# A change to a kernel

A Trainium2 kernel in Tile. Each change is traced through the code before it is run; then its result is given, and at the end why.

## The inputs

From the reference program:

~~~python
D_MODEL = 1024
BATCH = 1
SEQ = 256
DEPTH = 1
EPS = 1e-6
NEG_INF = -1e30
FORCE_SCORE = 1e9
ROPE_THETA = 500000.0
Q_BLOCK = 128
A_HEADS = 8
A_KV_HEADS = 2
A_HEAD_DIM = 64
A_ROPE_DIM = A_HEAD_DIM // 4
CMP_LEN = 32
CMP_STRIDE = 16
CMP_HIDDEN = 256
SLC_LEN = 64
SLC_TOPK = 16
WINDOW = 512
A_WIDTH = A_HEADS * A_HEAD_DIM
A_KV_WIDTH = A_KV_HEADS * A_HEAD_DIM
B_HEADS = 8
Q_LORA = 256
KV_LORA = 128
B_NOPE = 64
B_ROPE = 32
B_V = 64
B_QK = B_NOPE + B_ROPE
B_WIDTH = B_HEADS * B_V
MIX_WIDTH = A_WIDTH + B_WIDTH
IN_SIZES = (A_WIDTH, A_KV_WIDTH, A_KV_WIDTH, A_KV_WIDTH, A_KV_WIDTH, A_KV_WIDTH, A_KV_WIDTH,
            3 * A_HEADS, Q_LORA, KV_LORA, B_ROPE)
IN_WIDTH = sum(IN_SIZES)
P_HEADS = 8
N_KEYS = 128
N_EXPERTS = N_KEYS * N_KEYS
P_KEY_DIM = 256
P_TOPK = 16
P_CHUNK = 128
kernel_name = 'hybrid_nsa_mla_peer_layer'
~~~

The reference program's inputs, by name, type and shape:

~~~text
x: float32 [1, 256, 1024]
positions: int32 [1, 256]
norm1_gain: float32 [1, 1024]
w_in: float32 [1, 1024, 1720]
nsa_q_gain: float32 [1, 64]
nsa_kc_gain: float32 [1, 64]
nsa_ks_gain: float32 [1, 64]
nsa_kw_gain: float32 [1, 64]
cmp_pos: float32 [1, 32, 64]
cmp_k_w1: float32 [1, 2048, 256]
cmp_k_w2: float32 [1, 256, 64]
cmp_v_w1: float32 [1, 2048, 256]
cmp_v_w2: float32 [1, 256, 64]
mla_q_lora_gain: float32 [1, 256]
mla_w_uq: float32 [1, 256, 768]
mla_kv_lora_gain: float32 [1, 128]
mla_w_ukv: float32 [1, 128, 1024]
mla_q_gain: float32 [1, 96]
mla_k_gain: float32 [1, 96]
out_gain_a: float32 [1, 512]
out_gain_b: float32 [1, 512]
w_out: float32 [1, 1024, 1024]
norm2_gain: float32 [1, 1024]
peer_w_q: float32 [1, 1024, 2048]
peer_sub_keys: float32 [1, 8, 2, 128, 128]
peer_u: float32 [1, 16384, 1024]
peer_v: float32 [1, 16384, 1024]
~~~

## The kernel

This version passes the check below. Parts that the changes do not touch are left out, as marked.

~~~python
import numpy as np
import concourse.bacc as _bacc
import concourse.bass as bass
import concourse.tile as tile
from concourse import mybir
from concourse.bass_utils import run_bass_kernel_spmd
F32 = mybir.dt.float32
F32R = mybir.dt.float32r
F16 = mybir.dt.float16
BF16 = mybir.dt.bfloat16
I32 = mybir.dt.int32
U32 = mybir.dt.uint32
AF = mybir.ActivationFunctionType
ALU = mybir.AluOpType
AX = mybir.AxisListType
PSUM = bass.MemoryType.PSUM
EPS = 1e-6
NEG = -1e30
LOWEST = -3e38
ROPE_THETA = 500000.0
GSCALE = 32768.0
MAGIC = 12582912.0
TWO_PI = 6.283185307179586
PI_DOWN = 3.1415925025939941
C_ID = 0
C_SEL = 128
C_BLK = 256
C_CMN = 264
C_CM1 = 296
C_INV = 328
C_IOTA = 344
C_TRI = 472
C_I16 = 600
C_ONE = 616
C_N = 617
P_G1 = 0
P_G2 = 8
P_OG = 16
P_QL = 24
P_KVL = 26
P_POS = 27
P_N = 43
R_Q = 0
R_KS = 64
R_KW = 128
R_KC = 192
R_BQ = 256
R_BK = 352
R_N = 448
WIN_GROUPS = (256, 184, 256, 256, 256, 256, 256)
def _constants():
    c = np.zeros((128, C_N), np.float32)
    p = np.arange(128)
    c[:, C_ID:C_ID + 128] = np.eye(128)
    for r in range(4):
        for g in range(2):
            for n in range(15):
                c[g * 32 + n, C_SEL + r * 32 + g * 16 + n] = 1.0
    for m in range(8):
        c[m * 16:(m + 1) * 16, C_BLK + m] = 1.0
    for tt in range(2):
        t = tt * 128 + p
        for n in range(16):
            ok = (16 * n + 31 <= t) if n < 15 else np.zeros(128, bool)
            c[:, C_CMN + tt * 16 + n] = np.where(ok, 0.0, NEG if n < 15 else LOWEST)
            c[:, C_CM1 + tt * 16 + n] = ok
    c[:, C_INV:C_INV + 16] = (ROPE_THETA ** (-np.arange(0, 32, 2) / 32)).astype(np.float32)
    c[:, C_IOTA:C_IOTA + 128] = np.arange(128)
    c[:, C_TRI:C_TRI + 128] = np.where(np.arange(128)[None, :] <= p[:, None], 0.0, NEG)
    c[:, C_I16:C_I16 + 16] = np.arange(16)
    c[:, C_ONE] = 1.0
    return c
def body(tc, nc, ap, dbg=None):
    V, A, T, G, S = nc.vector, nc.scalar, nc.tensor, nc.gpsimd, nc.sync
    def tap(name, src):
        if dbg and name in dbg:
            S.dma_start(out=ap["dbg_" + name], in_=src)
    from contextlib import ExitStack
    with ExitStack() as ctx:
        pool = lambda name, bufs, **k: ctx.enter_context(tc.tile_pool(name=name, bufs=bufs, **k))
        cst = pool("cst", 1)
        big = pool("big", 1)
        rawp = pool("raw", 3)
        ring = pool("ring", 2)
        sm = pool("sm", 2)
        ps = pool("ps", 6, space=PSUM)
        acc = pool("acc", 2, space=PSUM)
        def slot(i, name, dt=F32):
            return big.tile([128, 4096], dt, tag="b%d" % i, name=name)
        class Ring:
            def __init__(self, ap, size, n):
                self.ap, self.size, self.n, self.i = ap, size, n, 0
            def __call__(self, w=None):
                o = (self.i % self.n) * self.size
                self.i += 1
                return self.ap[:, o:o + (w or self.size)]
        def bank(name):
            return ps.tile([128, 512], F32, tag="ps", name=name)
        def raw(name):
            return rawp.tile([128, 2048], F32, tag="raw", name=name)
        def small(shape, name, dt=F32, bufs=None):
            return sm.tile(shape, dt, tag=name, name=name, bufs=bufs or 2)
        def mm3(out, ahi, alo, bhi, blo, start, stop):
            T.matmul(out, lhsT=ahi, rhs=bhi, start=start, stop=False)
            T.matmul(out, lhsT=ahi, rhs=blo, start=False, stop=False)
            T.matmul(out, lhsT=alo, rhs=bhi, start=False, stop=stop)
        def rsqrt(out, ss, n, p=128, m=1):
            x = small([128, 16], "rs_x")[:p, :m]
            y = small([128, 16], "rs_y")[:p, :m]
            t = small([128, 16], "rs_t")[:p, :m]
            V.tensor_scalar(x, ss, 1.0 / n, EPS, op0=ALU.mult, op1=ALU.add)
            V.tensor_scalar(y.bitcast(U32), x.bitcast(U32), 1, None, op0=ALU.logical_shift_right)
            V.tensor_scalar(y.bitcast(I32), y.bitcast(I32), -1.0, float(0x5F3759DF), op0=ALU.mult, op1=ALU.add)
            V.tensor_scalar(x, x, -0.5, None, op0=ALU.mult)
            for i in range(3):
                o = out if i == 2 else y
                V.tensor_tensor(t, y, y, op=ALU.mult)
                V.tensor_tensor(t, t, x, op=ALU.mult)
                V.scalar_tensor_tensor(o, t, 1.5, y, op0=ALU.add, op1=ALU.mult)
# ... lines 120 to 129 left out
        for tt in range(2):
            S.dma_start(out=x[:, tt, :], in_=ap["x"][tt * 128:(tt + 1) * 128, :])
        con = cst.tile([128, C_N], F32, name="con")
        A.dma_start(out=con, in_=ap["con"])
        pp = cst.tile([128, P_N], F32, name="pp")
        A.dma_start(out=pp, in_=ap["pp"])
        ident = con[:, C_ID:C_ID + 128]
        one = con[:, C_ONE:C_ONE + 1]
        posi = cst.tile([128, 3], I32, name="posi")
        G.memset(posi, 0)
        for tt in range(2):
            A.dma_start(out=posi[:, tt:tt + 1], in_=bass.AP(tensor=ap["pos"].tensor, offset=tt * 128, ap=[[1, 128], [1, 1]]))
        for g in range(2):
            A.dma_start(out=posi[g * 32:g * 32 + 15, 2:3], in_=bass.AP(tensor=ap["pos"].tensor, offset=31, ap=[[16, 15], [1, 1]]))
        offs = np.cumsum([0] + [8 * g for g in WIN_GROUPS])
        def split_pack(src, i, w, name):
            r = raw(name)[:, :8 * w]
            S.dma_start(out=r, in_=src)
            d = slot(i, name + "s", F32R)
            hi, lo = d[:, :8 * w], d[:, 2048:2048 + 8 * w]
            A.activation(out=hi, in_=r, func=AF.Copy)
            V.tensor_tensor(lo, r, hi.bitcast(F32), op=ALU.subtract)
            return (hi.rearrange("p (k n) -> p k n", k=8), lo.rearrange("p (k n) -> p k n", k=8))
        def win_pack(gi, i):
            return split_pack(ap["win"][:, offs[gi]:offs[gi + 1]], i, WIN_GROUPS[gi], "win%d" % gi)
        def transposed_split(src, gain_col, dst):
            for tt in range(2):
                for kk in range(2):
                    b = bank("tx")
                    for k in range(4):
                        c = kk * 4 + k
                        T.transpose(b[:, k * 128:(k + 1) * 128], src[:, tt, c * 128:(c + 1) * 128], ident)
                    f = r_tsf().rearrange("p (k n) -> p k n", k=4)
                    V.tensor_tensor(f, b.rearrange("p (k n) -> p k n", k=4),
                                    pp[:, gain_col + kk * 4:gain_col + kk * 4 + 4, None].broadcast_to((128, 4, 128)), op=ALU.mult)
                    h = dst[:, kk * 4:kk * 4 + 4, 0, tt * 128:(tt + 1) * 128]
                    A.activation(out=h, in_=f, func=AF.Copy)
                    V.tensor_tensor(dst[:, kk * 4:kk * 4 + 4, 1, tt * 128:(tt + 1) * 128], f, h.bitcast(F32), op=ALU.subtract)
        def norm_rows(src, name):
            ss = small([128, 2], name + "_ss")
            rs = small([128, 2], name + "_rs")
            xs = xs1.rearrange("p (t d) -> p t d", t=2)
            for tt in range(2):
                A.activation(out=xs[:, tt, :], in_=src[:, tt, :], func=AF.Square, accum_out=ss[:, tt:tt + 1])
            rsqrt(rs, ss, 1024.0, 128, 2)
            for tt in range(2):
                V.tensor_scalar(xs[:, tt, :], src[:, tt, :], rs[:, tt:tt + 1], None, op0=ALU.mult)
            return xs
        xnT = cst.tile([128, 8, 2, 256], F32R, name="xnT", tag="xT")
        xs = norm_rows(x, "n1")
        transposed_split(xs, P_G1, xnT)
        rope = cst.tile([128, 4, 48], F32, name="rope")
        posf = cst.tile([128, 3], F32, name="posf")
        V.tensor_copy(posf, posi)
        ang, kf, cosf, sinf = (rope[:, i, :] for i in range(4))
        for i in range(3):
            V.tensor_scalar(ang[:, i * 16:(i + 1) * 16], con[:, C_INV:C_INV + 16], posf[:, i:i + 1], None, op0=ALU.mult)
        V.tensor_scalar(kf, ang, 1.0 / TWO_PI, None, op0=ALU.mult)
        V.tensor_scalar(kf, kf, MAGIC, None, op0=ALU.add)
        V.tensor_scalar(kf, kf, MAGIC, None, op0=ALU.subtract)
        c1 = 6.28125
        c2 = float(np.float32(round((TWO_PI - c1) * 2 ** 20) / 2 ** 20))
# ... lines 192 to 195 left out
        A.activation(out=sinf, in_=ang, func=AF.Sin)
        V.scalar_tensor_tensor(kf, ang, -1.0, ang, op0=ALU.mult, op1=ALU.max)
        V.tensor_scalar(kf, kf, -1.0, TWO_PI / 4, op0=ALU.mult, op1=ALU.add)
        A.activation(out=cosf, in_=kf, func=AF.Sin)
        V.tensor_scalar(ang, sinf, -1.0, None, op0=ALU.mult)
        nsin = ang
        def rotate(X, H, half, col, step, p=128, dst=None):
            cv = cosf[:p, col * 16:(col + 1) * 16:step][:, None, None, :].broadcast_to((p, H, 2, half))
            sv = sinf[:p, col * 16:(col + 1) * 16:step][:, None, :].broadcast_to((p, H, half))
            nv = nsin[:p, col * 16:(col + 1) * 16:step][:, None, :].broadcast_to((p, H, half))
            t1 = r_rt1(H * 2 * half)[:p].rearrange("p (h a f) -> p h a f", h=H, a=2)
            t2 = r_rt2(H * 2 * half)[:p].rearrange("p (h a f) -> p h a f", h=H, a=2)
            Xv = X.rearrange("p h (a f) -> p h a f", a=2)
            D = Xv if dst is None else dst.rearrange("p h (a f) -> p h a f", a=2)
            V.tensor_tensor(t1, Xv, cv, op=ALU.mult)
            V.tensor_tensor(t2[:, :, 0, :], Xv[:, :, 1, :], nv, op=ALU.mult)
            V.tensor_tensor(t2[:, :, 1, :], Xv[:, :, 0, :], sv, op=ALU.mult)
            V.tensor_tensor(D, t1, t2, op=ALU.add)
# ... lines 214 to 221 left out
        A.dma_start(out=wsm[:, 0:2560], in_=ap["wu"])
        rows = ap["rows"].tensor
        A.dma_start(out=gA[:, 0:8, :], in_=bass.AP(tensor=rows, offset=R_Q, ap=[[0, 128], [0, 8], [1, 64]]))
        A.dma_start(out=gA[:, 8:10, :], in_=bass.AP(tensor=rows, offset=R_KS, ap=[[0, 128], [0, 2], [1, 64]]))
        A.dma_start(out=gA[:, 10:12, :], in_=bass.AP(tensor=rows, offset=R_KW, ap=[[0, 128], [0, 2], [1, 64]]))
        A.dma_start(out=gB, in_=bass.AP(tensor=rows, offset=R_KC, ap=[[0, 128], [1, 256]]))
        A.dma_start(out=w2, in_=ap["w2"])
        V.tensor_scalar(gA[:, 0:8, :], gA[:, 0:8, :], 0.125, None, op0=ALU.mult)
        V.tensor_scalar(gB[:, 64:160], gB[:, 64:160], float(np.float32(96 ** -0.5)), None, op0=ALU.mult)
        gKC, gBQ, gBK = gB[:, 0:64], gB[:, 64:160], gB[:, 160:256]
        tri = cst.tile([128, 2, 128], BF16, name="tri")
        V.tensor_copy(tri[:, 0, :], con[:, C_TRI:C_TRI + 128])
        V.tensor_copy(tri[:, 1, :], ident)
        trim, idb = tri[:, 0, :], tri[:, 1, :]
        scrB = slot(7, "scrB")
        cqT = scrB[:, 3072:3584].rearrange("p (k t) -> p k t", k=2)
        ckvT = scrB[:, 3584:3840]
# ... lines 239 to 242 left out
        for tt in range(2):
# ... lines 244 to 263 left out
            V.reciprocal(gate[:, tt, :], gate[:, tt, :])
            bt = bank("lowT")
            for k in range(3):
                T.transpose(bt[:, k * 128:(k + 1) * 128], cqn[tt][:, k * 128:(k + 1) * 128], ident)
            for k in range(2):
                V.tensor_scalar(cqT[:, k, tt * 128:(tt + 1) * 128], bt[:, k * 128:(k + 1) * 128], pp[:, P_QL + k:P_QL + k + 1], None, op0=ALU.mult)
            V.tensor_scalar(ckvT[:, tt * 128:(tt + 1) * 128], bt[:, 256:384], pp[:, P_KVL:P_KVL + 1], None, op0=ALU.mult)
        hi1, lo1 = win_pack(2, 2)
        cm = slot(6, "cm")
        kT2 = cm[:, 0:1024].rearrange("p (v g t) -> p v g t", v=2, g=2)
        blk = cm[:, 1024:3072].rearrange("p (v c g n) -> p v c g n", v=2, c=16, g=2)
        b = bank("kvT")
        for v in range(2):
            for k in range(8):
                mm3(b[:, v * 256:(v + 1) * 256], hi1[:, k, v * 128:(v + 1) * 128], lo1[:, k, v * 128:(v + 1) * 128],
                    xnT[:, k, 0, :], xnT[:, k, 1, :], k == 0, k == 7)
        G.memset(cm[:, 1024:3072], 0.0)
        bv = b.rearrange("p (v t) -> p v t", v=2)
        for g in range(2):
            A.activation(out=kT2[0:64, :, g, :], in_=bv[g * 64:(g + 1) * 64, :, :], func=AF.Copy)
# ... lines 284 to 297 left out
        vB = ring.tile([128, 1024], F32, tag="hi", name="vB").rearrange("p (t n) -> p t n", t=2)
# ... lines 299 to 302 left out
        for tt in range(2):
# ... lines 304 to 347 left out
        for tt in range(2):
# ... lines 349 to 362 left out
            for r in range(4):
                T.transpose(bt[:, r * 128:(r + 1) * 128], qa[:, 2 * r:2 * r + 2, :], ident)
            A.activation(out=qTa[:, :, tsl], in_=bt.rearrange("p (r t) -> p r t", r=4), func=AF.Copy)
            bt = bank("aT2")
            for r in range(2):
                T.transpose(bt[:, r * 128:(r + 1) * 128], qa[:, 8 + 2 * r:10 + 2 * r, :], ident)
            A.activation(out=kTa[:, :, tsl], in_=bt[:, :256].rearrange("p (r t) -> p r t", r=2), func=AF.Copy)
        bh = bank("hid")
        for v in range(2):
            w1v = []
            for ch in range(2):
                w1 = raw("w1")
                S.dma_start(out=w1, in_=ap["w1"][v][:, ch * 2048:(ch + 1) * 2048])
                w1v.append(w1.rearrange("p (c m) -> p c m", c=8))
            for half in range(2):
                o = bh[:, (v * 2 + half) * 64:(v * 2 + half + 1) * 64]
                for c in range(16):
                    T.matmul(o, lhsT=w1v[c // 8][:, c % 8, half * 128:(half + 1) * 128], rhs=blk[:, v, c, :, :], start=(c == 0), stop=(c == 15))
        hg = cm[:, 3072:3328].rearrange("p (v f n) -> p v f n", v=2, f=2)
        A.activation(out=hg, in_=bh[:, :256].rearrange("p (v f n) -> p v f n", v=2, f=2), func=AF.Gelu_apprx_tanh)
        b2 = bank("cmp2")
        for v in range(2):
            for half in range(2):
                T.matmul(b2[:64, v * 64:(v + 1) * 64], lhsT=hg[:, v, half, :], rhs=w2[:, v, half, :], start=(half == 0), stop=(half == 1))
        kc = cm[:64, 3328:3392]
        vc = cm[:64, 3392:3456]
        Z = cm[:64, 3456:3584]
        kcT = cm[:, 3584:3648]
# ... lines 391 to 394 left out
        A.activation(out=kc, in_=b2[:64, 0:64], func=AF.Square, accum_out=ssc)
        rsqrt(rsc, ssc, 64.0, 64, 1)
        A.activation(out=vc, in_=b2[:64, 64:128], func=AF.Copy)
# ... lines 398 to 409 left out
        ro = cst.tile([128, 2, 2], F32, name="ro")
        ev = [0]
        def evac(dst, src):
            ev[0] ^= 1
            if ev[0]:
                A.activation(out=dst, in_=src, func=AF.Copy)
            else:
                V.tensor_copy(dst, src)
        def finish(o, tt, ab):
            tsl = slice(tt * 128, (tt + 1) * 128)
            ov = o.rearrange("p (c t) -> p c t", c=4)
# ... lines 421 to 432 left out
        PT = slot(3, "PT")
        for tt in (1, 0):
# ... lines 435 to 438 left out
            oB = acc.tile([128, 512], F32, tag="acc", name="oB")
            for hp in range(8 // hb):
# ... lines 441 to 449 left out
                P = Pt[:, (hp % 4) * 512:(hp % 4 + 1) * 512].rearrange("p (h n) -> p h n", h=hb)
# ... lines 451 to 470 left out
        for tt in (1, 0):
# ... lines 472 to 474 left out
            oA = acc.tile([128, 512], F32, tag="acc", name="oA")
# ... lines 476 to 543 left out
        hs = nc.dram_tensor("hs", (256, 1024), F32, kind="Internal").ap()
        for tt in range(2):
            S.dma_start(out=hs[tt * 128:(tt + 1) * 128, :], in_=h[:, tt, :])
        xtT = cst.tile([128, 8, 2, 256], F32R, name="xtT", tag="xT")
        xs = norm_rows(h, "n2")
        transposed_split(xs, P_G2, xtT)
        tap("xtT", xtT.bitcast(F32))
        def wtile(src, name):
            hi = ring.tile([128, 1024], F32R, tag="hi", name=name + "h")
            lo = ring.tile([128, 1024], F32R, tag="lo", name=name + "l")
            A.activation(out=hi, in_=src, func=AF.Copy)
            V.tensor_tensor(lo, src, hi.bitcast(F32), op=ALU.subtract)
            return hi, lo
        def xproj(out, hi, lo):
            hv = hi.rearrange("p (k m) -> p k m", k=8)
            lv = lo.rearrange("p (k m) -> p k m", k=8)
            for k in range(8):
                mm3(out, hv[:, k, :], lv[:, k, :], xtT[:, k, 0, :], xtT[:, k, 1, :], k == 0, k == 7)
        keys = slot(5, "keys")
        S.dma_start(out=keys[:, 0:2048], in_=ap["keys"])
        sqq = keys[:, 2048:3072]
        qT = slot(6, "qT").rearrange("p (m t) -> p m t", m=16)
        sc = slot(7, "sc").rearrange("p (t m n) -> p t m n", t=2, m=16)
        bss = acc.tile([128, 512], F32, tag="acc", name="qss")
        for m2 in range(8):
            r = raw("wq")
            S.dma_start(out=r, in_=ap["wq"][:, m2 * 2048:(m2 + 1) * 2048])
            b = bank("q")
            for i in range(2):
                hi, lo = wtile(r[:, i * 1024:(i + 1) * 1024], "wq")
                xproj(b[:, i * 256:(i + 1) * 256], hi, lo)
            A.activation(out=qT[:, 2 * m2:2 * m2 + 2, :], in_=b.rearrange("p (m t) -> p m t", m=2), func=AF.Copy)
            sqv = sqq[:, (m2 % 2) * 512:(m2 % 2 + 1) * 512]
            A.activation(out=sqv, in_=b, func=AF.Square)
            for tt in range(2):
                for i in range(2):
                    T.matmul(bss[:, tt * 8 + m2:tt * 8 + m2 + 1], lhsT=sqv[:, i * 256 + tt * 128:i * 256 + (tt + 1) * 128], rhs=one,
                             start=(i == 0), stop=(i == 1))
            bs = bank("s")
            for tt in range(2):
                for i in range(2):
                    m = 2 * m2 + i
                    T.matmul(bs[:, (tt * 2 + i) * 128:(tt * 2 + i + 1) * 128], lhsT=qT[:, m, tt * 128:(tt + 1) * 128],
                             rhs=keys[:, m * 128:(m + 1) * 128], start=True, stop=True)
            V.tensor_copy(sc[:, :, 2 * m2:2 * m2 + 2, :], bs.rearrange("p (t m n) -> p t m n", t=2, m=2))
        rq = cst.tile([128, 16], F32, name="rq")
        rsqrt(rq, bss[:, 0:16], 256.0, 128, 16)
        tk = slot(0, "tk")
        cand = tk[:, 0:2048].rearrange("p (h a b) -> p h a b", h=8, a=16)
        candf = tk[:, 0:2048].rearrange("p (h n) -> p h n", h=8)
        top = tk[:, 2048:2304].rearrange("p (m k) -> p m k", m=16)
        ixf = tk[:, 2304:2560].rearrange("p (m k) -> p m k", m=16)
        vals = tk[:, 2560:2688].rearrange("p (h k) -> p h k", h=8)
        res = tk[:, 2688:2688 + 384].rearrange("p (a m) -> p a m", a=3)
        abf = tk[:, 3072:3328].rearrange("p (a m) -> p a m", a=2)
        eq = sqq
        ixu = cst.tile([128, 16, 16], U32, name="ixu")
        ciu = cst.tile([128, 8, 16], U32, name="ciu")
        abu = cst.tile([128, 2, 128], U32, name="abu")
        idxT = cst.tile([128, 2, 2, 128], F32, name="idxT")
        gT = cst.tile([128, 2, 2, 128], F32, name="gT")
        ghx = cst.tile([128, 128], F16, name="ghx")
        def topk_steps(tt):
            for m in range(16):
                v8 = top[:, m, :]
                s = sc[:, tt, m, :]
                V.max(out=v8[:, 0:8], in_=s)
                V.max_index(out=ixu[:, m, 0:8], in_max=v8[:, 0:8], in_values=s)
                V.match_replace(out=s, in_to_replace=v8[:, 0:8], in_values=s, imm_value=LOWEST)
                V.max(out=v8[:, 8:16], in_=s)
                V.max_index(out=ixu[:, m, 8:16], in_max=v8[:, 8:16], in_values=s)
                yield
            V.tensor_copy(ixf, ixu)
            tv = top.rearrange("p (h two) k -> p h two k", two=2)
            V.tensor_tensor(cand, tv[:, :, 0, :, None].broadcast_to((128, 8, 16, 16)), tv[:, :, 1, None, :].broadcast_to((128, 8, 16, 16)), op=ALU.add)
            yield
            for h in range(8):
                v8 = vals[:, h, :]
                s = candf[:, h, :]
                V.max(out=v8[:, 0:8], in_=s)
                V.max_index(out=ciu[:, h, 0:8], in_max=v8[:, 0:8], in_values=s)
                V.match_replace(out=s, in_to_replace=v8[:, 0:8], in_values=s, imm_value=LOWEST)
                V.max(out=v8[:, 8:16], in_=s)
                V.max_index(out=ciu[:, h, 8:16], in_max=v8[:, 8:16], in_values=s)
                yield
            cf = ciu.rearrange("p h k -> p (h k)")
            V.tensor_scalar(abu[:, 0, :], cf, 4, None, op0=ALU.logical_shift_right)
            V.tensor_scalar(abu[:, 1, :], cf, 15, None, op0=ALU.bitwise_and)
            V.tensor_copy(abf, abu)
            iv = ixf.rearrange("p (h two) k -> p h two k", two=2)
            i16 = con[:, C_I16:C_I16 + 16]
            for w in range(2):
                for q in range(2):
                    e4 = eq.rearrange("p (h k a) -> p h k a", h=4, k=16)
                    e3 = eq.rearrange("p (m a) -> p m a", m=64)
                    V.tensor_tensor(e3, i16[:, None, :].broadcast_to((128, 64, 16)),
                                    abf[:, w, q * 64:(q + 1) * 64, None].broadcast_to((128, 64, 16)), op=ALU.is_equal)
                    V.tensor_tensor(e4, e4, iv[:, q * 4:(q + 1) * 4, w, None, :].broadcast_to((128, 4, 16, 16)), op=ALU.mult)
                    V.tensor_reduce(out=res[:, w, q * 64:(q + 1) * 64], in_=e3, axis=AX.X, op=ALU.add)
                    yield
            g = res[:, 2, :].rearrange("p (h k) -> p h k", h=8)
            V.tensor_tensor(g, vals, vals[:, :, 0:1].broadcast_to((128, 8, 16)), op=ALU.subtract)
            V.tensor_tensor(g, g, rq[:, tt * 8:(tt + 1) * 8, None].broadcast_to((128, 8, 16)), op=ALU.mult)
            A.activation(out=g, in_=g, func=AF.Exp)
            s8 = small([128, 8], "s8")
            V.tensor_reduce(out=s8, in_=g, axis=AX.X, op=ALU.add)
            V.reciprocal(s8, s8)
            V.tensor_scalar(s8, s8, GSCALE, None, op0=ALU.mult)
            V.tensor_tensor(g, g, s8[:, :, None].broadcast_to((128, 8, 16)), op=ALU.mult)
            bt = bank("rT")
            for i in range(3):
                T.transpose(bt[:, i * 128:(i + 1) * 128], res[:, i, :], ident)
            V.tensor_copy(idxT[:, tt, :, :], bt[:, 0:256].rearrange("p (a t) -> p a t", a=2))
            V.tensor_copy(ghx, bt[:, 256:384])
            V.tensor_copy(gT[:, tt, 0, :], ghx)
            V.tensor_tensor(gT[:, tt, 1, :], bt[:, 256:384], gT[:, tt, 0, :], op=ALU.subtract)
            yield
        def all_topk():
            for tt in range(2):
                yield from topk_steps(tt)
        work = all_topk()
        Bt = []
        for j2 in range(64):
            if j2 % 8 == 0:
                Bt.append(slot((2, 3, 4, 1, 6, 5, 7, 0)[j2 // 8], "B%d" % (j2 // 8)).rearrange("p (j t) -> p j t", j=16))
            r = raw("u")
            S.dma_start(out=r, in_=ap["u"][j2])
            b = bank("a")
            for i in range(2):
                hi, lo = wtile(r[:, i * 1024:(i + 1) * 1024], "u")
                xproj(b[:, i * 256:(i + 1) * 256], hi, lo)
            jj = (j2 % 8) * 2
            A.activation(out=Bt[-1][:, jj:jj + 2, :], in_=b.rearrange("p (j t) -> p j t", j=2), func=AF.Gelu_apprx_tanh)
            if j2 >= 2:
                for _ in range(2):
                    next(work, None)
        for _ in work:
            pass
        iot = cst.tile([128, 128], F16, name="iot")
        V.tensor_copy(iot, con[:, C_IOTA:C_IOTA + 128])
        for t4 in range(64):
            b = bank("g")
            for i in range(4):
                t = t4 * 4 + i
                tt, tl = t // 128, t % 128
                o = small([128, 3, 128], "oh", F16, bufs=8)
                V.tensor_scalar(o[:, 0, :], iot, idxT[:, tt, 0, tl:tl + 1], None, op0=ALU.is_equal)
                for q in range(2):
                    V.tensor_scalar(o[:, 1 + q, :], iot, idxT[:, tt, 1, tl:tl + 1], gT[:, tt, q, tl:tl + 1], op0=ALU.is_equal, op1=ALU.mult)
                for q in range(2):
                    T.matmul(b[:, i * 128:(i + 1) * 128], lhsT=o[:, 0, :], rhs=o[:, 1 + q, :], start=(q == 0), stop=(q == 1))
            bv = b.rearrange("p (i j) -> p i j", i=4)
            for jb in range(8):
                dst = Bt[jb][:, :, t4 * 4:t4 * 4 + 4]
                V.tensor_tensor(dst, bv[:, :, jb * 16:(jb + 1) * 16].rearrange("p i j -> p j i"), dst, op=ALU.mult)
        ya = [[bank("y") for n in range(2)] for tt in range(2)]
        for j2 in range(64):
            r = raw("v")
            S.dma_start(out=r, in_=ap["v"][:, j2 * 2048:(j2 + 1) * 2048])
            for i in range(2):
                j = j2 * 2 + i
                hi, lo = wtile(r[:, i * 1024:(i + 1) * 1024], "v")
                w = Bt[j // 16][:, j % 16, :]
                wh = ring.tile([128, 2, 256], F32R, tag="w", name="w")
                A.activation(out=wh[:, 0, :], in_=w, func=AF.Copy)
                V.tensor_tensor(wh[:, 1, :], w, wh[:, 0, :].bitcast(F32), op=ALU.subtract)
                for tt in range(2):
                    tsl = slice(tt * 128, (tt + 1) * 128)
                    for q, src in ((0, hi), (0, lo), (1, hi)):
                        for n in range(2):
                            T.matmul(ya[tt][n], lhsT=wh[:, q, tsl], rhs=src[:, n * 512:(n + 1) * 512],
                                     start=(j == 0 and q == 0 and src is hi), stop=(j == 127 and q == 1))
        hr = raw("hr").rearrange("p (t d) -> p t d", t=2)
        for tt in range(2):
            S.dma_start(out=hr[:, tt, :], in_=hs[tt * 128:(tt + 1) * 128, :])
        for tt in range(2):
            for n in range(2):
                hv = hr[:, tt, n * 512:(n + 1) * 512]
                V.scalar_tensor_tensor(hv, ya[tt][n], 1.0 / GSCALE, hv, op0=ALU.mult, op1=ALU.add)
                S.dma_start(out=ap["out"][tt * 128:(tt + 1) * 128, n * 512:(n + 1) * 512], in_=hv)
IN_SIZES = (512, 128, 128, 128, 128, 128, 128, 24, 256, 128, 32)
def layout(x, positions, norm1_gain, w_in,
# ... lines 726 to 728 left out
           out_gain_a, out_gain_b, w_out,
           norm2_gain, peer_w_q, peer_sub_keys, peer_u, peer_v):
    n = np.asarray
    off = np.cumsum((0,) + IN_SIZES)
# ... lines 733 to 746 left out
    wukv = n(mla_w_ukv)[0].reshape(128, 8, 2, 64).transpose(0, 2, 1, 3).reshape(128, 1024)
    wu = np.concatenate([n(mla_w_uq)[0].reshape(2, 128, 768).transpose(1, 0, 2).reshape(128, 1536), wukv], axis=1)
    w1 = np.stack([n(m)[0].reshape(16, 128, 256).transpose(1, 0, 2).reshape(128, 4096) for m in (cmp_k_w1, cmp_v_w1)])
    w2 = np.stack([n(m)[0].reshape(2, 128, 64).transpose(1, 0, 2) for m in (cmp_k_w2, cmp_v_w2)], axis=1).reshape(128, 256)
    wo = n(w_out)[0]
    woa = wo[:512].reshape(2, 4, 64, 1024).transpose(1, 0, 2, 3).reshape(4, 128, 1024)
    wo = np.concatenate([woa, wo[512:].reshape(4, 128, 1024)], axis=0)
    wout = wo.reshape(8, 128, 4, 256).transpose(1, 2, 0, 3).reshape(128, 8192)
    wq = n(peer_w_q)[0].reshape(8, 128, 16, 128).transpose(1, 2, 0, 3).reshape(128, 16384)
    keys = n(peer_sub_keys)[0].reshape(16, 128, 128).transpose(2, 0, 1).reshape(128, 2048)
    u = n(peer_u)[0].reshape(128, 64, 2, 8, 128).transpose(1, 4, 2, 3, 0).reshape(64, 128, 2048)
    v = n(peer_v)[0].reshape(128, 131072)
    d = dict(x=n(x)[0], pos=n(positions), con=_constants(), pp=pp, rows=rows, win=win, wu=wu, w1=w1, w2=w2,
             wout=wout, wq=wq, keys=keys, u=u, v=v)
    return {k: np.ascontiguousarray(a) for k, a in d.items()}
def kernel(x, positions, norm1_gain, w_in,
           nsa_q_gain, nsa_kc_gain, nsa_ks_gain, nsa_kw_gain,
# ... lines 764 to 774 left out
    ap = {k: nc.dram_tensor(k, a.shape, mybir.dt.from_np(a.dtype), kind="ExternalInput").ap() for k, a in arrays.items()}
    ap["out"] = nc.dram_tensor("out", (256, 1024), F32, kind="ExternalOutput").ap()
# ... lines 777 to 781 left out
~~~

## The check

Each version is built for the chip and then run in the instruction-level simulator with its race detector on. The run must end, and the outputs must be finite and agree with the reference within bounds. A version can fail by a data race, a semaphore race, a deadlock, NaN or inf, wrong values, a read of memory that it has not written, or a refusal by the build. The simulator fills memory that was never written with NaN and refuses most reads of bytes that still belong to an earlier tile. Tile gives a tile its slot at its first write; tiles of one tag take their slots in the order in which the code first writes them, while other ready work may be reordered; a deadlock over slots is found when the kernel is built.

## Change 1, to the kernel above

~~~diff
--- before.py
+++ after.py
@@ -79,12 +79,12 @@
     with ExitStack() as ctx:
         pool = lambda name, bufs, **k: ctx.enter_context(tc.tile_pool(name=name, bufs=bufs, **k))
         cst = pool("cst", 1)
-        big = pool("big", 1)
-        rawp = pool("raw", 3)
-        ring = pool("ring", 2)
+        rawp = pool("raw", 5)
+        ring = pool("ring", 3)
         sm = pool("sm", 2)
-        ps = pool("ps", 6, space=PSUM)
-        acc = pool("acc", 2, space=PSUM)
+        ps = pool("ps", 4, space=PSUM)
+        acc = pool("acc", 4, space=PSUM)
+        big = tc.alloc_tile_pool(name="big", bufs=1)
         def slot(i, name, dt=F32):
             return big.tile([128, 4096], dt, tag="b%d" % i, name=name)
         class Ring:
@@ -97,7 +97,7 @@
         def bank(name):
             return ps.tile([128, 512], F32, tag="ps", name=name)
         def raw(name):
-            return rawp.tile([128, 2048], F32, tag="raw", name=name)
+            return rawp.tile([128, 1024], F32, tag="raw", name=name)
         def small(shape, name, dt=F32, bufs=None):
             return sm.tile(shape, dt, tag=name, name=name, bufs=bufs or 2)
         def mm3(out, ahi, alo, bhi, blo, start, stop):
@@ -143,12 +143,14 @@
             A.dma_start(out=posi[g * 32:g * 32 + 15, 2:3], in_=bass.AP(tensor=ap["pos"].tensor, offset=31, ap=[[16, 15], [1, 1]]))
         offs = np.cumsum([0] + [8 * g for g in WIN_GROUPS])
         def split_pack(src, i, w, name):
-            r = raw(name)[:, :8 * w]
-            S.dma_start(out=r, in_=src)
             d = slot(i, name + "s", F32R)
             hi, lo = d[:, :8 * w], d[:, 2048:2048 + 8 * w]
-            A.activation(out=hi, in_=r, func=AF.Copy)
-            V.tensor_tensor(lo, r, hi.bitcast(F32), op=ALU.subtract)
+            for q in range(2):
+                r = raw(name)[:, :4 * w]
+                cs = slice(q * 4 * w, (q + 1) * 4 * w)
+                S.dma_start(out=r, in_=src[:, cs])
+                A.activation(out=hi[:, cs], in_=r, func=AF.Copy)
+                V.tensor_tensor(lo[:, cs], r, hi[:, cs].bitcast(F32), op=ALU.subtract)
             return (hi.rearrange("p (k n) -> p k n", k=8), lo.rearrange("p (k n) -> p k n", k=8))
         def win_pack(gi, i):
             return split_pack(ap["win"][:, offs[gi]:offs[gi + 1]], i, WIN_GROUPS[gi], "win%d" % gi)
@@ -178,7 +180,8 @@
         xnT = cst.tile([128, 8, 2, 256], F32R, name="xnT", tag="xT")
         xs = norm_rows(x, "n1")
         transposed_split(xs, P_G1, xnT)
-        rope = cst.tile([128, 4, 48], F32, name="rope")
+        cm = slot(6, "cm")
+        rope = cm[:, 3648:3840].rearrange("p (a n) -> p a n", a=4)
         posf = cst.tile([128, 3], F32, name="posf")
         V.tensor_copy(posf, posi)
         ang, kf, cosf, sinf = (rope[:, i, :] for i in range(4))
@@ -229,7 +232,7 @@
         V.tensor_scalar(gA[:, 0:8, :], gA[:, 0:8, :], 0.125, None, op0=ALU.mult)
         V.tensor_scalar(gB[:, 64:160], gB[:, 64:160], float(np.float32(96 ** -0.5)), None, op0=ALU.mult)
         gKC, gBQ, gBK = gB[:, 0:64], gB[:, 64:160], gB[:, 160:256]
-        tri = cst.tile([128, 2, 128], BF16, name="tri")
+        tri = cm[:, 3840:3968].bitcast(BF16).rearrange("p (a n) -> p a n", a=2)
         V.tensor_copy(tri[:, 0, :], con[:, C_TRI:C_TRI + 128])
         V.tensor_copy(tri[:, 1, :], ident)
         trim, idb = tri[:, 0, :], tri[:, 1, :]
@@ -269,7 +272,6 @@
                 V.tensor_scalar(cqT[:, k, tt * 128:(tt + 1) * 128], bt[:, k * 128:(k + 1) * 128], pp[:, P_QL + k:P_QL + k + 1], None, op0=ALU.mult)
             V.tensor_scalar(ckvT[:, tt * 128:(tt + 1) * 128], bt[:, 256:384], pp[:, P_KVL:P_KVL + 1], None, op0=ALU.mult)
         hi1, lo1 = win_pack(2, 2)
-        cm = slot(6, "cm")
         kT2 = cm[:, 0:1024].rearrange("p (v g t) -> p v g t", v=2, g=2)
         blk = cm[:, 1024:3072].rearrange("p (v c g n) -> p v c g n", v=2, c=16, g=2)
         b = bank("kvT")
@@ -370,14 +372,14 @@
         bh = bank("hid")
         for v in range(2):
             w1v = []
-            for ch in range(2):
+            for ch in range(4):
                 w1 = raw("w1")
-                S.dma_start(out=w1, in_=ap["w1"][v][:, ch * 2048:(ch + 1) * 2048])
-                w1v.append(w1.rearrange("p (c m) -> p c m", c=8))
+                S.dma_start(out=w1, in_=ap["w1"][v][:, ch * 1024:(ch + 1) * 1024])
+                w1v.append(w1.rearrange("p (c m) -> p c m", c=4))
             for half in range(2):
                 o = bh[:, (v * 2 + half) * 64:(v * 2 + half + 1) * 64]
                 for c in range(16):
-                    T.matmul(o, lhsT=w1v[c // 8][:, c % 8, half * 128:(half + 1) * 128], rhs=blk[:, v, c, :, :], start=(c == 0), stop=(c == 15))
+                    T.matmul(o, lhsT=w1v[c // 4][:, c % 4, half * 128:(half + 1) * 128], rhs=blk[:, v, c, :, :], start=(c == 0), stop=(c == 15))
         hg = cm[:, 3072:3328].rearrange("p (v f n) -> p v f n", v=2, f=2)
         A.activation(out=hg, in_=bh[:, :256].rearrange("p (v f n) -> p v f n", v=2, f=2), func=AF.Gelu_apprx_tanh)
         b2 = bank("cmp2")
@@ -548,61 +550,75 @@
         xs = norm_rows(h, "n2")
         transposed_split(xs, P_G2, xtT)
         tap("xtT", xtT.bitcast(F32))
-        def wtile(src, name):
-            hi = ring.tile([128, 1024], F32R, tag="hi", name=name + "h")
-            lo = ring.tile([128, 1024], F32R, tag="lo", name=name + "l")
-            A.activation(out=hi, in_=src, func=AF.Copy)
-            V.tensor_tensor(lo, src, hi.bitcast(F32), op=ALU.subtract)
-            return hi, lo
-        def xproj(out, hi, lo):
-            hv = hi.rearrange("p (k m) -> p k m", k=8)
-            lv = lo.rearrange("p (k m) -> p k m", k=8)
-            for k in range(8):
-                mm3(out, hv[:, k, :], lv[:, k, :], xtT[:, k, 0, :], xtT[:, k, 1, :], k == 0, k == 7)
-        keys = slot(5, "keys")
-        S.dma_start(out=keys[:, 0:2048], in_=ap["keys"])
-        sqq = keys[:, 2048:3072]
-        qT = slot(6, "qT").rearrange("p (m t) -> p m t", m=16)
-        sc = slot(7, "sc").rearrange("p (t m n) -> p t m n", t=2, m=16)
-        bss = acc.tile([128, 512], F32, tag="acc", name="qss")
-        for m2 in range(8):
-            r = raw("wq")
-            S.dma_start(out=r, in_=ap["wq"][:, m2 * 2048:(m2 + 1) * 2048])
-            b = bank("q")
-            for i in range(2):
-                hi, lo = wtile(r[:, i * 1024:(i + 1) * 1024], "wq")
-                xproj(b[:, i * 256:(i + 1) * 256], hi, lo)
-            A.activation(out=qT[:, 2 * m2:2 * m2 + 2, :], in_=b.rearrange("p (m t) -> p m t", m=2), func=AF.Copy)
-            sqv = sqq[:, (m2 % 2) * 512:(m2 % 2 + 1) * 512]
-            A.activation(out=sqv, in_=b, func=AF.Square)
-            for tt in range(2):
-                for i in range(2):
-                    T.matmul(bss[:, tt * 8 + m2:tt * 8 + m2 + 1], lhsT=sqv[:, i * 256 + tt * 128:i * 256 + (tt + 1) * 128], rhs=one,
-                             start=(i == 0), stop=(i == 1))
-            bs = bank("s")
-            for tt in range(2):
-                for i in range(2):
-                    m = 2 * m2 + i
-                    T.matmul(bs[:, (tt * 2 + i) * 128:(tt * 2 + i + 1) * 128], lhsT=qT[:, m, tt * 128:(tt + 1) * 128],
-                             rhs=keys[:, m * 128:(m + 1) * 128], start=True, stop=True)
-            V.tensor_copy(sc[:, :, 2 * m2:2 * m2 + 2, :], bs.rearrange("p (t m n) -> p t m n", t=2, m=2))
-        rq = cst.tile([128, 16], F32, name="rq")
-        rsqrt(rq, bss[:, 0:16], 256.0, 128, 16)
-        tk = slot(0, "tk")
+        big.release()
+        bpool = pool("bp", 1, reuse_waits="tile")
+        B = bpool.tile([128, 128, 256], F32, name="B")
+        Bf = B.rearrange("p j t -> p (j t)")
+        qT = Bf[:, 64 * 256:80 * 256].rearrange("p (m t) -> p m t", m=16)
+        keys = Bf[:, 80 * 256:88 * 256]
+        sqq = Bf[:, 88 * 256:92 * 256]
+        tk = Bf[:, 96 * 256:112 * 256]
+        sc = Bf[:, 112 * 256:128 * 256].rearrange("p (t m n) -> p t m n", t=2, m=16)
         cand = tk[:, 0:2048].rearrange("p (h a b) -> p h a b", h=8, a=16)
         candf = tk[:, 0:2048].rearrange("p (h n) -> p h n", h=8)
         top = tk[:, 2048:2304].rearrange("p (m k) -> p m k", m=16)
         ixf = tk[:, 2304:2560].rearrange("p (m k) -> p m k", m=16)
         vals = tk[:, 2560:2688].rearrange("p (h k) -> p h k", h=8)
-        res = tk[:, 2688:2688 + 384].rearrange("p (a m) -> p a m", a=3)
+        res = tk[:, 2688:3072].rearrange("p (a m) -> p a m", a=3)
         abf = tk[:, 3072:3328].rearrange("p (a m) -> p a m", a=2)
+        ixu = tk[:, 3328:3584].bitcast(U32).rearrange("p (m k) -> p m k", m=16)
+        ciu = tk[:, 3584:3712].bitcast(U32).rearrange("p (h k) -> p h k", h=8)
+        abu = tk[:, 3712:3968].bitcast(U32).rearrange("p (a m) -> p a m", a=2)
         eq = sqq
-        ixu = cst.tile([128, 16, 16], U32, name="ixu")
-        ciu = cst.tile([128, 8, 16], U32, name="ciu")
-        abu = cst.tile([128, 2, 128], U32, name="abu")
-        idxT = cst.tile([128, 2, 2, 128], F32, name="idxT")
-        gT = cst.tile([128, 2, 2, 128], F32, name="gT")
-        ghx = cst.tile([128, 128], F16, name="ghx")
+        rq = cst.tile([128, 16], F32, name="rq")
+        idx = cst.tile([128, 2, 256], F16, name="idx")
+        gf = cst.tile([128, 2, 256], F16, name="gf")
+        iot = cst.tile([128, 128, 4], F16, name="iot")
+        V.tensor_copy(iot, con[:, C_IOTA:C_IOTA + 128, None].broadcast_to((128, 128, 4)))
+        S.dma_start(out=keys, in_=ap["keys"])
+        state = {"done": 0, "routed": 0}
+        NQ, NU = 16, 128
+        N = NQ + 2 * NU
+        raws, parts, pend = {}, {}, {}
+        def load(s):
+            if s >= N:
+                return
+            r = raw("raw")
+            if s < NQ:
+                src = ap["wq"][:, s * 1024:(s + 1) * 1024]
+            elif s < NQ + NU:
+                src = ap["u"][s - NQ]
+            else:
+                src = ap["v"][:, (s - NQ - NU) * 1024:(s - NQ - NU + 1) * 1024]
+            S.dma_start(out=r, in_=src)
+            raws[s] = r
+        def split(s):
+            if s >= N:
+                return
+            src = raws.pop(s)
+            hi = ring.tile([128, 1024], F32R, tag="hi", name="hi")
+            lo = ring.tile([128, 1024], F32R, tag="lo", name="lo")
+            A.activation(out=hi, in_=src, func=AF.Copy)
+            e = G if (s < NQ + NU and s % 2) else V
+            e.tensor_tensor(lo, src, hi.bitcast(F32), op=ALU.subtract)
+            parts[s] = (hi, lo)
+            if s >= NQ + NU + 2:
+                wsplit(s - NQ - NU)
+        wparts = {}
+        def wsplit(j):
+            w = ring.tile([128, 2, 256], F32R, tag="w", name="w", bufs=2)
+            A.activation(out=w[:, 0, :], in_=B[:, j, :], func=AF.Copy)
+            V.tensor_tensor(w[:, 1, :], B[:, j, :], w[:, 0, :].bitcast(F32), op=ALU.subtract)
+            wparts[j] = w
+        def xproj(out, s):
+            hi, lo = parts.pop(s)
+            hv = hi.rearrange("p (k m) -> p k m", k=8)
+            lv = lo.rearrange("p (k m) -> p k m", k=8)
+            for k in range(8):
+                for q in range(2):
+                    T.matmul(out, lhsT=hv[:, k, :], rhs=xtT[:, k, q, :], start=(k == 0 and q == 0), stop=False)
+            for k in range(8):
+                T.matmul(out, lhsT=lv[:, k, :], rhs=xtT[:, k, 0, :], start=False, stop=(k == 7))
         def topk_steps(tt):
             for m in range(16):
                 v8 = top[:, m, :]
@@ -650,75 +666,133 @@
             V.reciprocal(s8, s8)
             V.tensor_scalar(s8, s8, GSCALE, None, op0=ALU.mult)
             V.tensor_tensor(g, g, s8[:, :, None].broadcast_to((128, 8, 16)), op=ALU.mult)
+            yield
             bt = bank("rT")
             for i in range(3):
                 T.transpose(bt[:, i * 128:(i + 1) * 128], res[:, i, :], ident)
-            V.tensor_copy(idxT[:, tt, :, :], bt[:, 0:256].rearrange("p (a t) -> p a t", a=2))
-            V.tensor_copy(ghx, bt[:, 256:384])
-            V.tensor_copy(gT[:, tt, 0, :], ghx)
-            V.tensor_tensor(gT[:, tt, 1, :], bt[:, 256:384], gT[:, tt, 0, :], op=ALU.subtract)
+            tsl = slice(tt * 128, (tt + 1) * 128)
+            V.tensor_copy(idx[:, :, tsl], bt[:, 0:256].rearrange("p (a t) -> p a t", a=2))
+            V.tensor_copy(gf[:, 0, tsl], bt[:, 256:384])
+            V.tensor_tensor(gf[:, 1, tsl], bt[:, 256:384], gf[:, 0, tsl], op=ALU.subtract)
             yield
-        def all_topk():
+        def onehots(t4):
+            tsl = slice(t4 * 4, t4 * 4 + 4)
+            o2 = small([128, 128, 4], "o2", F16, bufs=1)
+            o = small([128, 3, 128, 4], "oh", F16)
+            bc = lambda a: a[:, None, tsl].broadcast_to((128, 128, 4))
+            V.tensor_tensor(o[:, 0], iot, bc(idx[:, 0, :]), op=ALU.is_equal)
+            V.tensor_tensor(o2, iot, bc(idx[:, 1, :]), op=ALU.is_equal)
+            for q in range(2):
+                V.tensor_tensor(o[:, 1 + q], o2, bc(gf[:, q, :]), op=ALU.mult)
+            return o
+        def route_mm(o):
+            b = acc.tile([128, 512], F32, tag="acc", name="g").rearrange("p (i j) -> p i j", i=4)
+            for i in range(4):
+                for q in range(2):
+                    T.matmul(b[:, i, :], lhsT=o[:, 0, :, i], rhs=o[:, 1 + q, :, i], start=(q == 0), stop=(q == 1))
+            return b
+        def route_out(b, t4):
+            n = state["done"]
+            bv = b.rearrange("p i j -> p j i")
+            tsl = slice(t4 * 4, t4 * 4 + 4)
+            V.tensor_tensor(B[:, :n, tsl], bv[:, :n, :], B[:, :n, tsl], op=ALU.mult)
+            if n < 128:
+                A.activation(out=B[:, n:, tsl], in_=bv[:, n:, :], func=AF.Copy)
+            state["routed"] = t4 * 4 + 4
+        def work_steps():
             for tt in range(2):
                 yield from topk_steps(tt)
-        work = all_topk()
-        Bt = []
-        for j2 in range(64):
-            if j2 % 8 == 0:
-                Bt.append(slot((2, 3, 4, 1, 6, 5, 7, 0)[j2 // 8], "B%d" % (j2 // 8)).rearrange("p (j t) -> p j t", j=16))
-            r = raw("u")
-            S.dma_start(out=r, in_=ap["u"][j2])
-            b = bank("a")
-            for i in range(2):
-                hi, lo = wtile(r[:, i * 1024:(i + 1) * 1024], "u")
-                xproj(b[:, i * 256:(i + 1) * 256], hi, lo)
-            jj = (j2 % 8) * 2
-            A.activation(out=Bt[-1][:, jj:jj + 2, :], in_=b.rearrange("p (j t) -> p j t", j=2), func=AF.Gelu_apprx_tanh)
-            if j2 >= 2:
+            q1 = q2 = None
+            for t4 in range(66):
+                if q2 is not None:
+                    route_out(q2, t4 - 2)
+                q2 = route_mm(q1) if q1 is not None else None
+                q1 = onehots(t4) if t4 < 64 else None
+                yield
+                yield
+        work = work_steps()
+        with tc.manual_schedule():
+            for s in range(4):
+                load(s)
+            split(0)
+            split(1)
+            bss = acc.tile([128, 512], F32, tag="acc", name="qss")
+            b = None
+            for s in range(NQ):
+                load(s + 4)
+                split(s + 2)
+                if s % 2 == 0:
+                    b = bank("q")
+                m2 = s // 2
+                xproj(b[:, (s % 2) * 256:(s % 2) * 256 + 256], s)
+                if s % 2 == 0:
+                    if s:
+                        pend["scores"]()
+                    continue
+                A.activation(out=qT[:, 2 * m2:2 * m2 + 2, :], in_=b.rearrange("p (m t) -> p m t", m=2), func=AF.Copy)
+                sqv = sqq[:, (m2 % 2) * 512:(m2 % 2 + 1) * 512]
+                A.activation(out=sqv, in_=b, func=AF.Square)
+                def scores(m2=m2, sqv=sqv):
+                    for tt in range(2):
+                        for i in range(2):
+                            T.matmul(bss[:, tt * 8 + m2:tt * 8 + m2 + 1], lhsT=sqv[:, i * 256 + tt * 128:i * 256 + (tt + 1) * 128],
+                                     rhs=one, start=(i == 0), stop=(i == 1))
+                    bs = bank("s")
+                    for tt in range(2):
+                        for i in range(2):
+                            m = 2 * m2 + i
+                            T.matmul(bs[:, (tt * 2 + i) * 128:(tt * 2 + i + 1) * 128], lhsT=qT[:, m, tt * 128:(tt + 1) * 128],
+                                     rhs=keys[:, m * 128:(m + 1) * 128], start=True, stop=True)
+                    A.activation(out=sc[:, :, 2 * m2:2 * m2 + 2, :], in_=bs.rearrange("p (t m n) -> p t m n", t=2, m=2), func=AF.Copy)
+                pend["scores"] = scores
+                if s > 2:
+                    for _ in range(2):
+                        next(work, None)
+            for s in range(NQ, NQ + NU):
+                j = s - NQ
+                load(s + 4)
+                split(s + 2)
+                if s % 2 == 0:
+                    b = bank("a")
+                xproj(b[:, (s % 2) * 256:(s % 2) * 256 + 256], s)
+                if j == 0:
+                    pend["scores"]()
+                    rsqrt(rq, bss[:, 0:16], 256.0, 128, 16)
+                if s % 2:
+                    td = state["routed"]
+                    dst = B[:, j - 1:j + 1, :]
+                    bv = b.rearrange("p (j t) -> p j t", j=2)
+                    if td < 256:
+                        A.activation(out=dst[:, :, td:], in_=bv[:, :, td:], func=AF.Gelu_apprx_tanh)
+                    if td > 0:
+                        a = ring.tile([128, 2, 256], F32, tag="w", name="gl", bufs=2)
+                        A.activation(out=a[:, :, :td], in_=bv[:, :, :td], func=AF.Gelu_apprx_tanh)
+                        V.tensor_tensor(dst[:, :, :td], a[:, :, :td], dst[:, :, :td], op=ALU.mult)
+                    state["done"] = j + 1
                 for _ in range(2):
                     next(work, None)
-        for _ in work:
-            pass
-        iot = cst.tile([128, 128], F16, name="iot")
-        V.tensor_copy(iot, con[:, C_IOTA:C_IOTA + 128])
-        for t4 in range(64):
-            b = bank("g")
-            for i in range(4):
-                t = t4 * 4 + i
-                tt, tl = t // 128, t % 128
-                o = small([128, 3, 128], "oh", F16, bufs=8)
-                V.tensor_scalar(o[:, 0, :], iot, idxT[:, tt, 0, tl:tl + 1], None, op0=ALU.is_equal)
-                for q in range(2):
-                    V.tensor_scalar(o[:, 1 + q, :], iot, idxT[:, tt, 1, tl:tl + 1], gT[:, tt, q, tl:tl + 1], op0=ALU.is_equal, op1=ALU.mult)
-                for q in range(2):
-                    T.matmul(b[:, i * 128:(i + 1) * 128], lhsT=o[:, 0, :], rhs=o[:, 1 + q, :], start=(q == 0), stop=(q == 1))
-            bv = b.rearrange("p (i j) -> p i j", i=4)
-            for jb in range(8):
-                dst = Bt[jb][:, :, t4 * 4:t4 * 4 + 4]
-                V.tensor_tensor(dst, bv[:, :, jb * 16:(jb + 1) * 16].rearrange("p i j -> p j i"), dst, op=ALU.mult)
-        ya = [[bank("y") for n in range(2)] for tt in range(2)]
-        for j2 in range(64):
-            r = raw("v")
-            S.dma_start(out=r, in_=ap["v"][:, j2 * 2048:(j2 + 1) * 2048])
-            for i in range(2):
-                j = j2 * 2 + i
-                hi, lo = wtile(r[:, i * 1024:(i + 1) * 1024], "v")
-                w = Bt[j // 16][:, j % 16, :]
-                wh = ring.tile([128, 2, 256], F32R, tag="w", name="w")
-                A.activation(out=wh[:, 0, :], in_=w, func=AF.Copy)
-                V.tensor_tensor(wh[:, 1, :], w, wh[:, 0, :].bitcast(F32), op=ALU.subtract)
+            for _ in work:
+                pass
+            wsplit(0)
+            wsplit(1)
+            ya = [[bank("y") for n in range(2)] for tt in range(2)]
+            for s in range(NQ + NU, N):
+                j = s - NQ - NU
+                load(s + 4)
+                split(s + 2)
+                (hi, lo), wh = parts.pop(s), wparts.pop(j)
                 for tt in range(2):
                     tsl = slice(tt * 128, (tt + 1) * 128)
                     for q, src in ((0, hi), (0, lo), (1, hi)):
                         for n in range(2):
                             T.matmul(ya[tt][n], lhsT=wh[:, q, tsl], rhs=src[:, n * 512:(n + 1) * 512],
                                      start=(j == 0 and q == 0 and src is hi), stop=(j == 127 and q == 1))
-        hr = raw("hr").rearrange("p (t d) -> p t d", t=2)
+        hr = [raw("hr") for tt in range(2)]
         for tt in range(2):
-            S.dma_start(out=hr[:, tt, :], in_=hs[tt * 128:(tt + 1) * 128, :])
+            S.dma_start(out=hr[tt], in_=hs[tt * 128:(tt + 1) * 128, :])
         for tt in range(2):
             for n in range(2):
-                hv = hr[:, tt, n * 512:(n + 1) * 512]
+                hv = hr[tt][:, n * 512:(n + 1) * 512]
                 V.scalar_tensor_tensor(hv, ya[tt][n], 1.0 / GSCALE, hv, op0=ALU.mult, op1=ALU.add)
                 S.dma_start(out=ap["out"][tt * 128:(tt + 1) * 128, n * 512:(n + 1) * 512], in_=hv)
 IN_SIZES = (512, 128, 128, 128, 128, 128, 128, 24, 256, 128, 32)
@@ -754,7 +828,7 @@
     wout = wo.reshape(8, 128, 4, 256).transpose(1, 2, 0, 3).reshape(128, 8192)
     wq = n(peer_w_q)[0].reshape(8, 128, 16, 128).transpose(1, 2, 0, 3).reshape(128, 16384)
     keys = n(peer_sub_keys)[0].reshape(16, 128, 128).transpose(2, 0, 1).reshape(128, 2048)
-    u = n(peer_u)[0].reshape(128, 64, 2, 8, 128).transpose(1, 4, 2, 3, 0).reshape(64, 128, 2048)
+    u = n(peer_u)[0].reshape(128, 128, 8, 128).transpose(1, 3, 2, 0).reshape(128, 128, 1024)
     v = n(peer_v)[0].reshape(128, 131072)
     d = dict(x=n(x)[0], pos=n(positions), con=_constants(), pp=pp, rows=rows, win=win, wu=wu, w1=w1, w2=w2,
              wout=wout, wq=wq, keys=keys, u=u, v=v)
~~~

### Trace

1. The diff, in order.
- Pools: raw goes from 3 buffers of 2048 columns to 5 of 1024; ring from 2 to 3; ps/acc from 6/2 to 4/4 banks. `big` is allocated last and can be released.
- `split_pack` works in two halves.
- `cm = slot(6)` is taken earlier; `rope` sits at columns 3648:3840 and `tri` at 3840:3968.
- w1 arrives in four chunks of 1024.
- After the second norm, `big.release()`; one tile `B` [128,128,256] also carries qT, keys, sqq, tk and sc.
- New or rewritten helpers `load`, `split`, `wsplit`, `xproj`, `onehots`, `route_mm`, `route_out`, run inside `tc.manual_schedule()`.
- hr becomes two raw tiles; u becomes 128 chunks.

2. SBUF space. B is 128·256·4 = 131072 bytes, and the eight b-slots are 8·16384 = 131072. Raw: 5·4096 = 20480 against 24576, so −4096. Ring hi and lo each gain one 4096 buffer, so +8192; `w` keeps 2·2048. `oh` is 2·3072 = 6144 against 8·768 = 6144; o2 adds 1024. From cst leave rope 768, tri 512, ixu 1024, ciu 512, abu 1024, idxT 2048, gT 2048, ghx 256 and old iot 256, together 8448; idx, gf and iot add 3072. Net: −4096 + 8192 + 1024 − 8448 + 3072 = −256 bytes. A hidden ring tag could alter this, but the printed lines do not grow the total.

3. PSUM space is 4 + 4 = 8 banks. Manual part: `b`, "s" and "rT" take at most three ps banks together. The four "y" tiles take all four after the last "a" is evacuated. acc holds qss plus at most two g tiles. The attention's bank counts are left out.

4. `split_pack`: the widest half is 4·256 = 1024 columns, exactly one raw tile, and both halves of hi and lo are written. For w1, `w1v[c // 4][:, c % 4, ...]` reaches c = 15 at chunk 3, index 3. Four raw tiles are live of five; the next v reuses slots whose matmuls precede it. Both are sound.

5. Do rope or tri overlap other cm columns? kT2 is 0:1024, blk 1024:3072, hg to 3328, kc to 3392, vc to 3456, Z to 3584, kcT to 3648. The zeroing memset stops at 3072. tri as BF16 needs 256 elements, which is 128 floats. No printed overlap. Other users of slot 6, and lines 391 to 394, are left out.

6. `big.release()`: which big data is read afterwards? Later code uses xtT, con, hs, ident and one; con and xtT are in cst, hs is DRAM. The reads of h and xs come before the release. B's first writes must wait for those accessors, which the pool's tile waits name. The printed lines show no later read of a released view.

7. Scratch inside B. qT is rows 64–79, keys 80–87, sqq 88–91, tk 96–111, sc 112–127. Does routing or Gelu overwrite them while live? Each tt of top-k yields 16+1+8+4+1+1 = 31 times, so 62. The wq loop advances at s = 3,5,…,15, giving 14. At s = 3, scores for m2 = 0 ran at s = 2, so sc m = 0,1 exist; at s = 15, m2 = 6 ran at s = 14, so m = 12,13 exist. At j = 0, `pend["scores"]()` runs for m2 = 7 before m = 14,15. The remaining 48 top-k yields finish near j = 23. By then idx and gf hold the routing data in cst, and no Gelu row exceeds 23. The first route_out comes near j = 25 or 26, so all-row writes meet dead scratch. Tile orders the overlapping accesses.

8. Is each B element the product of Gelu and g exactly once? With n = done, route_out multiplies rows below n and copies g into rows n and up for its four tokens. A later pair j writes Gelu directly for t ≥ td and multiplies g by Gelu for t < td. `done` is raised only after the Gelu pair, so an even step does not include half a pair. Routing needs 132 yields; 62 + 132 = 194 is reached near j = 89, before the loop ends. At t4 = 64 the last matmul is emitted, and at 65 `route_out(q2, 63)` runs. No element is read unwritten.

9. Operands. idx up to 127 is exact in F16; gf holds the same high and residual F16 pair as the earlier product. o[:, 0, :, i] has 128 elements at step 4 and b[:, i, :] is 128 columns. route_out reads g on VectorE and ScalarE; Tile serializes two engines on one bank. The GpSimd subtraction touches only SBUF. u's transpose gives [j,p,k,i], matching `hv[:, k, :]`.

10. PSUM groups: xproj sets start only for k = 0, q = 0, then 23 matmuls without it. The second half starts after the first half's group is complete. The Trainium skill's PSUM page says a first matmul clears bits, not data, over its bank, so the finished half survives. The y groups own separate banks.

11. Slots under the manual order. Raw: load(s+4) reuses tile s−1, already split. hi/lo: split(s+2) reuses s−1, whose xproj is already emitted. w: before the v loop `wsplit(0)` and `wsplit(1)` fill both buffers; at j = 0 `split(s + 2)` calls wsplit(2) before the matmuls that read w 0. Does that close a cycle?

12. Follow it. ScalarE's write of w 2 waits for TensorE's j = 0 matmuls. Those need hi 0, lo 0, w 0 and the y banks, all produced earlier on ScalarE and VectorE. Nothing TensorE needs at j = 0 stands behind w 2. The middle trip j = 64 is alike: w 66 waits for matmuls 64, with w 65 ready. At j = 127, split returns. With order kept per engine there is no cycle. If manual scheduling placed instructions in one global order, the build would find w 2 without a slot. The printed lines do not define that mode, so this stays a risk.

13. Tail: hr uses two raw tiles, each filled by a DMA before its add, and hs was stored earlier.

14. Weighing: data flow, space and routing counts close. The riskiest new access is the third w tile on two buffers; its dependencies run from ScalarE to an independent TensorE step, which closes it under per-engine order. A build deadlock is the leading alternative, ahead of a refusal from hidden space or slots. The forecast is a pass.

Verdict before the run: it passes the check (chance of passing: 64 in 100).

### Result

The version passed the check.

## Why change 1 passed

A near version deadlocked:

~~~text
DeadlockException: Deadlock detected!
Tile gl_7984 (needed by I-7985, InstActivation from kernel.py::767) is waiting for a slot of tag 'w' of pool 'ring' (bufs=2); all of that tag's slots are held by w_7923, w_7957.
Tile raw_8054 (needed by I-8055, InstDMACopy from kernel.py::593) is waiting for a slot of tag 'raw' (without tag= or offset=, a tile's tag is its name) of pool 'raw' (bufs=5); all of that tag's slots are held by raw_7917, raw_7951, raw_7991, raw_8012, raw_8033.
Tile y_7990 (needed by I-8007, InstMatmult from kernel.py::784) is waiting for a slot of tag 'ps' of pool 'ps' (bufs=4); all of that tag's slots are held by a_7926, y_7987, y_7988, y_7989.
[cut]
~~~

From that version to this one:

~~~diff
--- before.py
+++ after.py
@@ -602,13 +602,15 @@
             e = G if (s < NQ + NU and s % 2) else V
             e.tensor_tensor(lo, src, hi.bitcast(F32), op=ALU.subtract)
-            w = None
-            if s >= NQ + NU:
-                j = s - NQ - NU
-                w = ring.tile([128, 2, 256], F32R, tag="w", name="w", bufs=2)
-                A.activation(out=w[:, 0, :], in_=B[:, j, :], func=AF.Copy)
-                V.tensor_tensor(w[:, 1, :], B[:, j, :], w[:, 0, :].bitcast(F32), op=ALU.subtract)
-            parts[s] = (hi, lo, w)
+            parts[s] = (hi, lo)
+            if s >= NQ + NU + 2:
+                wsplit(s - NQ - NU)
+        wparts = {}
+        def wsplit(j):
+            w = ring.tile([128, 2, 256], F32R, tag="w", name="w", bufs=2)
+            A.activation(out=w[:, 0, :], in_=B[:, j, :], func=AF.Copy)
+            V.tensor_tensor(w[:, 1, :], B[:, j, :], w[:, 0, :].bitcast(F32), op=ALU.subtract)
+            wparts[j] = w
         def xproj(out, s):
-            hi, lo, _ = parts.pop(s)
+            hi, lo = parts.pop(s)
             hv = hi.rearrange("p (k m) -> p k m", k=8)
             lv = lo.rearrange("p (k m) -> p k m", k=8)
@@ -772,4 +774,6 @@
             for _ in work:
                 pass
+            wsplit(0)
+            wsplit(1)
             ya = [[bank("y") for n in range(2)] for tt in range(2)]
             for s in range(NQ + NU, N):
@@ -777,5 +781,5 @@
                 load(s + 4)
                 split(s + 2)
-                hi, lo, wh = parts.pop(s)
+                (hi, lo), wh = parts.pop(s), wparts.pop(j)
                 for tt in range(2):
                     tsl = slice(tt * 128, (tt + 1) * 128)
~~~

The easiest place to break was tag `w` of pool `ring`, with `bufs=2`. It holds the value-phase splits and also the Gelu scratch `a = ring.tile([128, 2, 256], F32, tag="w", name="gl", bufs=2)`. From j = 27 on, `td` is above 0 (256 from the pair at j = 91 on, since the last `route_out` runs in trip j = 89 after that trip's Gelu), so every later pair, the last included, needs a gl slot.

In the near version `split(s + 2)` made a `w` for every `s >= NQ + NU`. The calls at s = 142 and 143 therefore wrote w 0 and w 1 inside the u loop, before the last pair's gl. The message shows the cycle. gl_7984 waits on w_7923 and w_7957. Those are released only after the value matmuls. Of these, I-8007 needs y_7990, which waits for a bank while a_7926 holds one. a_7926 is likely the last projection bank, which the blocked Gelu must read. The wait of raw_8054 is likely downstream.

Here `if s >= NQ + NU + 2:` keeps w 0 and w 1 out of the u loop, and `wsplit(0)` and `wsplit(1)` come after it and after `work` is drained. The last gl then gets its slot first, the `a` bank is freed and the y tiles fit. The deciding rule comes from the checker's statement: tiles of one tag are first written in code order. The message confirms the held slots.

On a chip. No chip run of this version is shown, and a pass in the simulator leaves that open.

The trace in hindsight. The forecast was right. Steps 11 and 12 decided it: the third `w` waits on matmuls whose inputs come earlier. They missed that gl shares tag `w`, so the trace tested only half of the tag's users and never named why `wsplit(0)` and `wsplit(1)` stand after the u loop. Step 14 accordingly picks "the third w tile on two buffers" as the riskiest access, while the near run broke one tile user earlier. No step states a falsehood. Step 7's "near j = 25 or 26" is exactly 26; the net of −256 bytes, 62 yields and j = 89 recount correctly. Steps 3, 5 and 6 lean partly on left-out attention lines. The pass settles step 12's doubt about w 2 and step 2's doubt about hidden space for this build.

To carry over. When prefetching crosses from one loop into the next, list every tile that shares the prefetched tag, and check that the earlier loop's last user is first written before prefetched tiles hold all the slots until later matmuls.
